# A change to a kernel

A Trainium2 kernel in raw Bass. Each change is traced through the code before it is run; then its result is given, and at the end why.

## The inputs

From the reference program:

~~~python
D_MODEL = 1024
BATCH = 1
SEQ = 1024
DEPTH = 1
DEC_BATCH = 8
DEC_SEQ = 4
PAST_LEN = 1024
PAGE_SIZE = 128
HEAD_DIM = 64
A_HEADS = 8
A_KV_HEADS = 2
A_GROUP = A_HEADS // A_KV_HEADS
IDX_HEADS = 8
IDX_DIM = 64
TOPK_MAX = 256
B_HEADS = 4
N_GROUPS = 3
DILATED_GROUPS = ((128, 1), (512, 4), (2048, 16))
MEM_TOKENS = 256
MEM_HEADS = 4
D_FF = ((8 * D_MODEL // 3 + 255) // 256) * 256
ROPE_THETA = 10000.0
RMS_EPS = 1e-6
BLOCK_Q = 128
A_Q = A_HEADS * HEAD_DIM
A_KV = A_KV_HEADS * HEAD_DIM
IDX_Q = IDX_HEADS * IDX_DIM
B_W = B_HEADS * HEAD_DIM
MEM_W = MEM_HEADS * HEAD_DIM
IN_SPLITS = (A_Q, A_KV, A_KV, IDX_Q, IDX_DIM, IDX_HEADS) + (B_W,) * (3 * N_GROUPS) + (D_MODEL, D_MODEL)
D_IN = sum(IN_SPLITS)
SPLIT_OFFSETS = tuple(int(c) for c in np.cumsum(IN_SPLITS)[:-1])
ATTN_SCALE = HEAD_DIM ** -0.5
IDX_SCALE = (IDX_HEADS * IDX_DIM) ** -0.5
kernel_name = "hybrid_dsa_dilated_gated_decoder_step"
~~~

The reference program's inputs, by name, type and shape:

~~~text
x_prompt: float32 [1, 1024, 1024]
x_sample: float32 [8, 4, 1024]
mem_prompt: float32 [1, 256, 1024]
cache_attn_kv: float32 [1, 80, 128, 2, 2, 64]
cache_idx_k: float32 [1, 80, 128, 64]
cache_win1_kv: float32 [1, 8, 128, 2, 4, 64]
cache_win2_kv: float32 [1, 8, 512, 2, 4, 64]
cache_win3_kv: float32 [1, 8, 1024, 2, 4, 64]
cache_mem_kv: float32 [1, 8, 256, 2, 4, 64]
page_table: int32 [8, 8]
g_mix: float32 [1, 1024]
w_in: float32 [1, 1024, 5704]
w_br_a: float32 [1, 512, 1024]
w_br_b: float32 [1, 256, 1024]
w_out: float32 [1, 1024, 1024]
g_mem: float32 [1, 1024]
w_mem_q: float32 [1, 1024, 256]
w_mem_kv: float32 [1, 1024, 512]
w_mem_o: float32 [1, 256, 1024]
g_ffn: float32 [1, 1024]
w_ffn_in: float32 [1, 1024, 5632]
w_ffn_out: float32 [1, 2816, 1024]
g_final: float32 [1024]
~~~

## The kernel

This version passes the check below. Parts that the changes do not touch are left out, as marked.

~~~python
import numpy as np
import concourse.bass as bass
from concourse import mybir
from contextlib import ExitStack
F32 = mybir.dt.float32
F32R = mybir.dt.float32r
I32 = mybir.dt.int32
ALU = mybir.AluOpType
ACT = mybir.ActivationFunctionType
AX = mybir.AxisListType.X
P = 128
D = 1024
# ... lines 13 to 15 left out
DB, DS = 8, 4
NS = DB * DS
# ... lines 18 to 23 left out
HD = 64
AH, AKV = 8, 2
IH = 8
BH = 4
# ... lines 28 to 42 left out
PICKED = -3.0e38
PICKED_BELOW = -2.0e38
NEG = -1.0e30
PROJ = [("qi", C_QI, 256, 4), ("qki", C_QI + 256, 328, 5), ("a0", 0, 384, 6), ("a1", 384, 384, 4)]
for _g in range(3):
    PROJ += [(f"b{_g}0", C_B + ZB * _g, 384, 6), (f"b{_g}1", C_B + ZB * _g + 384, 384, 2)]
GATES = [("gate", C_GATE + 384 * m, min(384, D_IN - C_GATE - 384 * m), 0) for m in range(6)]
COLS = PROJ + GATES
RAW = 2
NIDX = 2
STEPS = [(n, i, None) for n in range(len(PROJ)) for i in range(TILES)]
for _n in range(len(PROJ), len(COLS)):
    STEPS += [(_n, m, third) for m in range(COLS[_n][2] // P) for third in range(3)]
FIRST_STEP = [min(s for s, st in enumerate(STEPS) if st[0] == n) for n in range(len(COLS))] + [len(STEPS)]
SEL_TILES = list(range(TOPK // P, NT))
PAIRS = [(i, hp) for i in reversed(SEL_TILES) for hp in range(IH // 2)]
PAIR_AT = {FIRST_STEP[NIDX] + 1 + p: p for p in range(len(PAIRS))}
SAMPLE_FROM = FIRST_STEP[NIDX] + 2 + len(PAIRS)
PAGES_AT = {SAMPLE_FROM + 2 * b: b for b in range(DB + 1)}
SUM_AT = SAMPLE_FROM + 2 * DB + 2
EARLY = 8
GATE_FROM = FIRST_STEP[len(PROJ)]
WIN_UNITS = [(g, b) for g in range(3) for b in range(DB)]
WIN_RES = (1, DS, DS)
WIN_KEYS = (P, P, HD)
LOADS_AT = {}
for _u in range(len(WIN_UNITS)):
    LOADS_AT.setdefault(GATE_FROM + 3 * _u // 2 - 4, []).append(_u)
# ... lines 71 to 77 stand in the diff
for _i in SEL_TILES:
    SEL_OFF[_i] = _o
    _o += (_i + 1) * P
SEL_OFF["s"] = _o
NKS = PAST + NS
SEL_COLS = _o + NKS
def constants():
    c = {}
    c["ident"] = np.eye(P, dtype=np.float32)
    half = HD // 2
    inv = (10000.0 ** (-np.arange(half) / half)).astype(np.float32)
    pos = np.concatenate([np.arange(SEQ), PAST + np.tile(np.arange(DS), DB)]).astype(np.float32)
    ang = (pos[:, None] * inv[None, :]).astype(np.float32)
    cos, sin = np.cos(ang).astype(np.float32), np.sin(ang).astype(np.float32)
    rope = np.zeros((TP, 2 * HD), np.float32)
    rope[:T] = np.concatenate([cos, cos, -sin, sin], axis=1)
    c["rope"] = rope
    q, k = np.arange(P)[:, None], np.arange(P)[None, :]
    c["tri_idx"] = np.where(k <= q, 0.0, MASKED).astype(np.float32)
    cur = np.where(k <= q, 0.0, NEG)
    prev = np.where(k >= q, 0.0, NEG)
    two = np.where((k <= q) & (k // HD == q // HD), 0.0, NEG)
    c["att_mask"] = np.concatenate([prev, cur, two], axis=1).astype(np.float32)
    b, t = np.arange(NS) // DS, np.arange(NS) % DS
    c["new_idx"] = np.where((b[:, None] == b[None]) & (t[None] <= t[:, None]), 0.0, MASKED).astype(np.float32)
    r = np.arange(2 * P)
    c["row_sel"] = (r[:, None] // IH == np.arange(NS)[None]).astype(np.float32).reshape(2, P, NS).transpose(1, 0, 2).reshape(P, 2 * NS).copy()
    c["row_exp"] = (np.arange(NS)[:, None] == r[None] // IH).astype(np.float32)
    row = np.arange(P)
    c["head_mask"] = np.concatenate([(row[:, None] % AH // 4 == np.arange(AKV)[None]), (row[:, None] % BH == np.arange(BH)[None])],
                                    axis=1).astype(np.float32)
    qb, qt = row // 16, row // 4 % DS
# ... lines 110 to 117 left out
def alloc(nc, ctx):
# ... lines 119 to 123 left out
    def sem(name):
        handles.append(nc.alloc_semaphore(name))
        return handles[-1]
    ctx.callback(lambda: (nc.clear_and_free_semaphores(handles), nc.all_engine_barrier()))
    return sb, ps, sem
def project_and_select(nc, d, sel, spare):
    ctx = ExitStack()
    with ctx:
        sb, ps, sem = alloc(nc, ctx)
# ... lines 133 to 140 left out
        ident = sb("ident1", [P, P])
        rope = sb("rope", [P, TILES, 2 * HD])
        z = sb("z", [P, 3, 384])
        rot = sb("rot", [P, 2, 384])
        tri = spare
        qi_t = sb("qi_t", [P, 4, (NT - 2) * P])
        ki_t = sb("ki_t", [P, TP])
        wi = sb("wi", [P, TILES, IH])
        wi_s = sb("wi_s", [P, TILES, IH])
        relu = sb("relu", [P, 4, D])
        m8 = sb("m8", [P, 3, 8])
        pages = sb("pages", [1, DB * NPG], I32)
        new_idx = sb("new_idx", [NS, NS])
        row_sel = sb("row_sel", [P, 2, NS])
        w_rows = sb("w_rows", [P, 2])
        qis_row = sb("qis_row", [P, 2, HD])
        qis_t = sb("qis_t", [HD, 2, P])
        ki_page = gain[:, :].rearrange("p (u j e) -> p u j e", u=2, j=NPG)
        kis_t = x_in[0:HD, :, :]
        flat_relu, flat_qi, flat_rope, flat_rot = [x[:, :, :].rearrange("p a b -> p (a b)") for x in (relu, qi_t, rope, rot)]
        q_near = relu
        k_near = x_in
        k_new = relu[0:NS, 3, 0:3 * 256].rearrange("p (g c) -> p g c", g=3)
        v_new = relu[0:3 * NS, 3, 768:1024]
        q_exp = gain[:, 0:768].rearrange("p (g h e) -> p g h e", g=3, h=BH)
        q_near_t = ki_t[:, 0:768].rearrange("p (g c r) -> p g c r", g=3, c=2)
        k_new_t = ki_t[:, 768:960].rearrange("p (g c r) -> p g c r", g=3, c=2)
        q_near_row = ki_t[:, 960:1152].rearrange("p (g e) -> p g e", g=3)
        win = flat_rope[:, 0:512]
# ... lines 170 to 176 stand in the diff
        pz = ps("pz", [P, 2, 512])
        pt = ps("pt", [P, 2, 512])
        big = ps("big", [P, 2, 1024])
        s_const = sem("s_const")
        s_x = [sem(f"s_x{u}") for u in range(2)]
        s_raw = [sem(f"s_raw{u}") for u in range(RAW)]
        s_whi = sem("s_whi")
        s_wlo = sem("s_wlo")
        s_ssq = sem("s_ssq")
        s_mean = sem("s_mean")
        s_sqrt = sem("s_sqrt")
        s_dve = sem("s_dve")
        s_xn = sem("s_xn")
        s_xt = sem("s_xt")
        s_nhi = sem("s_nhi")
        s_nlo = sem("s_nlo")
        s_pad = sem("s_pad")
        s_z = sem("s_z")
        s_zev = sem("s_zev")
        s_pool = sem("s_pool")
        s_rot = sem("s_rot")
        s_store = [sem(f"s_store{u}") for u in range(3)]
        s_zt = sem("s_zt")
        s_ztev = sem("s_ztev")
        s_wi = sem("s_wi")
        s_wis = sem("s_wis")
        s_dot = sem("s_dot")
# ... lines 204 to 209 left out
        s_kptev = sem("s_kptev")
        s_sdot = sem("s_sdot")
        s_srelu = sem("s_srelu")
        s_qst = sem("s_qst")
        s_qstev = sem("s_qstev")
        s_wsel = sem("s_wsel")
        s_ssum = sem("s_ssum")
        s_snew = sem("s_snew")
        s_scs = sem("s_scs")
        s_max = sem("s_max")
        s_near = [sem(f"s_near{u}") for u in range(3)]
        s_knear = [sem(f"s_knear{u}") for u in range(2)]
        s_vnear = [sem(f"s_vnear{u}") for u in range(4)]
        s_new = sem("s_new")
        s_mul = sem("s_mul")
        s_half = sem("s_half")
        s_quart = sem("s_quart")
        s_logit = sem("s_logit")
        s_qexp = sem("s_qexp")
        s_newt = sem("s_newt")
        s_newev = sem("s_newev")
        s_newlog = sem("s_newlog")
        s_lt = sem("s_lt")
        s_soft = sem("s_soft")
        s_e = sem("s_e")
        s_diff = sem("s_diff")
        s_w = sem("s_w")
# ... lines 237 to 243 stand in the diff
            if b < 2:
                sp.wait_ge(s_xn, TILES)
            else:
                sp.wait_ge(s_kpt, b - 1)
            for j in range(NPG):
                pg = sp.value_load(pages[0:1, b * NPG + j:b * NPG + j + 1], min_val=0, max_val=d["n_phys"] - 1)
                sp.dma_start(ki_page[:, b % 2, j, :], d["cache_idx_k"][bass.ds(pg, 1), :, :].rearrange("a p e -> (a p) e")).then_inc(s_kpage[b % 2], 16)
        def unit_rows(g, b):
            c = d["cache_win"][g][b]
            if g == 0:
                return c[0:P, :].unsqueeze(1)
            v = c.rearrange("(j r) c -> j r c", r=GROUPS[g][1])
            return v[:, 0:DS, :]
        def tokens(x, k, i):
            return n_all[x][:, k * T + i * P:k * T + i * P + P]
        def w_half(n, j):
            _, c0, nc_, _ = COLS[n]
            return d["w_in"][0, 4 * P * j:4 * P * (j + 1), c0:c0 + nc_].rearrange("(k p) c -> p k c", p=P)
        def rows(i):
            return (i * P, NS if i == NT else P)
        def stores(s):
            n, i, third = STEPS[s]
            kind, c0, ncol, _ = COLS[n]
            u = s % 3
            if third is not None:
                f = c0 - C_GATE + i * P
                return [(d["gates"][f:f + P, third * THIRD:(third + 1) * THIRD], z[:, u, 0:THIRD])]
# ... lines 271 to 273 left out
            def add(dst, a, b):
                out.append((dst, z[0:r, u, a:b]))
            if kind == "qi" and samp:
                add(d["z_qi"][:, 0:256], 0, 256)
            if kind == "qki":
                add(d["new_idx_k_sample"] if samp else d["new_idx_k_prompt"][r0:r0 + r, :], 256, 320)
                if samp:
                    add(d["z_qi"][:, 256:512], 0, 256)
                    out.append((d["z_wi"], wi[0:NS, NT, :]))
# ... lines 283 to 306 left out
        for s in range(len(STEPS)):
            count[s % 3] += 16 * len(stores(s))
            stored.append(count[s % 3])
        stored_all = list(count)
        dots = [(i, 2 * hp + e) for i, hp in PAIRS for e in range(2)]
        with nc.Block() as block:
            @block.sync
            def _(sp):
# ... lines 315 to 323 left out
                def load_half(n, j):
# ... lines 325 to 328 left out
                    sp.dma_start(w_raw[:, f % RAW, :, 0:COLS[n][2]], w_half(n, j)).then_inc(s_raw[f % RAW], 16)
                def load_near(u):
                    g, b = WIN_UNITS[u]
# ... lines 332 to 337 left out
                    if u >= 3:
                        sp.wait_ge(s_logit, u - 2)
                    sp.dma_start(q_near[:, u % 3, :], d["z_qb"][g][b * DS:(b + 1) * DS, :].rearrange("t c -> (t c)").partition_broadcast(P)).then_inc(s_near[u % 3], 16)
# ... lines 341 to 343 left out
                    sp.dma_start(k_near[0:WIN_KEYS[g], u % 2, 0:WIN_RES[g] * 256].rearrange("p (r c) -> p r c", c=256),
                                 src[:, :, 0:256]).then_inc(s_knear[u % 2], 16)
                def load_new():
# ... lines 347 to 353 left out
                    for g in range(3):
# ... lines 355 to 357 left out
                        sp.dma_start(v_new[NS * g:NS * g + NS, :], new[:, 512:768]).then_inc(s_new, 16)
                def load_values(u):
                    g, b = WIN_UNITS[u]
                    if u == 2:
                        sp.wait_ge(s_mul, len(WIN_UNITS))
                    if u >= 4:
                        sp.wait_ge(s_read, u - 3)
                    src = unit_rows(g, b)
                    sp.dma_start(v_near[u % 4][0:WIN_KEYS[g], 0:WIN_RES[g] * 256].rearrange("p (r c) -> p r c", c=256),
# ... lines 367 to 394 left out
                for s in range(FIRST_STEP[NIDX], len(STEPS)):
# ... lines 396 to 401 left out
                    if s == GATE_FROM + 4:
# ... lines 403 to 406 left out
                    if n + 2 < len(COLS) and k in (3, 6):
                        load_half(n + 2, k // 3 - 1)
                for u in range(4, len(WIN_UNITS)):
# ... lines 410 to 413 left out
            def _(act):
                def split_hi(n, j):
                    f = 2 * n + j
                    w = COLS[n][2]
# ... lines 418 to 429 left out
                def hi_norm(i):
                    r0, r = rows(i)
                    act.wait_ge(s_xt, i + 1)
                    for u in range(2):
                        a = act.activation(n_hi[:, 4 * u:4 * u + 4, r0:r0 + r], big[:, i % 2, 512 * u:512 * u + 512].rearrange("p (k c) -> p k c", c=P)[:, :, 0:r], ACT.Copy)
                    a.then_inc(s_nhi, 1)
                def evac(s):
# ... lines 437 to 444 left out
                    w = COLS[n][2]
                    if COLS[n][0] == "qki":
# ... lines 447 to 464 left out
                def store(s):
# ... lines 466 to 470 left out
                    if COLS[n][0] == "qki":
# ... lines 472 to 474 left out
                def step(s):
# ... lines 476 to 479 left out
                    if n + 1 < len(COLS) and k in (min(2, last), min(5, last)):
# ... lines 481 to 505 left out
                    step(s)
                def relu_pair(p):
                    i, hp = PAIRS[p]
                    n = (i + 1) * P
                    for e in range(2):
                        j = 2 * p + e
                        act.wait_ge(s_dot, p + 1)
                        if j >= 4:
                            act.wait_ge(s_acc, j - 3)
                        act.activation(relu[:, j % 4, 0:n], big[:, e, 0:n], ACT.Relu).then_inc(s_relu, 1)
                def take_pages(b):
                    act.wait_ge(s_kpt, b + 1)
                    if b >= 2:
                        act.wait_ge(s_sdot, b - 1)
                    act.activation(kis_t[:, b % 2, :], pt[0:HD, :, :].rearrange("p a c -> p (a c)"), ACT.Copy).then_inc(s_kptev, 1)
                def take_new():
                    act.wait_ge(s_newt, 1)
                    act.activation(ki_t[:, 0:768], big[:, 0, 0:768], ACT.Copy)
                    act.activation(ki_t[:, 768:960], pt[:, 1, 0:6 * NS], ACT.Copy).then_inc(s_newev, 1)
                def exp_near():
                    act.wait_ge(s_soft, 1)
                    for g in range(3):
                        c, w = P * g, WIN_KEYS[g]
                        act.activation(probs[:, c:c + w], probs[:, c:c + w], ACT.Exp, scale=-1.0, bias=st[:, 2, g:g + 1], accum_out=st[:, 3, g:g + 1])
                        c = 384 + NS * g
                        e = act.activation(probs[:, c:c + NS], probs[:, c:c + NS], ACT.Exp, scale=-1.0, bias=st[:, 2, g:g + 1], accum_out=st[:, 4, g:g + 1])
                    e.then_inc(s_e, 1)
                    act.wait_ge(s_diff, 1)
# ... lines 534 to 542 stand in the diff
                    act.activation(srelu[:, u, 0:PAST], big[:, u, :], ACT.Relu).then_inc(s_srelu, 1)
                for s in range(FIRST_STEP[NIDX], len(STEPS)):
                    n, i, third = STEPS[s]
                    k = s - FIRST_STEP[n]
                    last = FIRST_STEP[n + 1] - FIRST_STEP[n] - 1
                    evac(s)
                    if n + 1 < len(COLS):
                        if last < 5:
                            if k == last:
                                split_hi(n + 1, 0)
                                split_hi(n + 1, 1)
                        elif k in (2, 5):
                            split_hi(n + 1, 0 if k == 2 else 1)
                    if s < FIRST_STEP[NIDX] + 2:
                        evac_t(s - 2)
                    if s in PAIR_AT:
                        relu_pair(PAIR_AT[s])
                    if s == SAMPLE_FROM - 1:
                        act.wait_ge(s_qst, 1)
                        act.activation(qis_t[:, :, :], pt[0:HD, 0, 0:2 * P].rearrange("p (a c) -> p a c", a=2), ACT.Copy).then_inc(s_qstev, 1)
                    if s in PAGES_AT:
                        b = PAGES_AT[s]
                        if b < DB:
                            take_pages(b)
                        if b in (4, 8):
                            relu_past(b // 4 - 1)
                    if s == SUM_AT - 1:
                        act.wait_ge(s_snew, 1)
                        for u in range(2):
                            a = act.activation(srelu[:, u, PAST:NKS], pt[:, 0, u * NS:(u + 1) * NS], ACT.Relu)
                        a.then_inc(s_srelu, 1)
                    if SUM_AT <= s < SUM_AT + 3:
                        c = s - SUM_AT
                        act.wait_ge(s_ssum, c + 1)
                        o = SEL_OFF["s"] + c * THIRD
                        act.activation(sel[0:NS, o:o + THIRD], pt[0:NS, 1, 0:THIRD], ACT.Copy).then_inc(s_scs, 1)
                    if s == NEW_AT:
                        take_new()
                    if s == LOGITS_AT + 1:
                        exp_near()
# ... lines 583 to 595 stand in the diff
                    f = 2 * n + j
                    w = COLS[n][2]
                    pool.wait_ge(s_whi, f + 1)
                    pool.tensor_tensor(w_lo[:, n % 2, 4 * j:4 * j + 4, 0:w], w_raw[:, f % RAW, :, 0:w],
                                       w_hi[:, n % 2, 4 * j:4 * j + 4, 0:w].bitcast(F32), ALU.subtract).then_inc(s_wlo, 1)
                done = [0]
                def rotate(s):
                    n, i, _ = STEPS[s]
                    nh = COLS[n][3]
                    u = s % 3
                    pool.wait_ge(s_zev, s + 1)
                    if s:
                        pool.wait_ge(s_rot, s)
                    zh = z[:, u, 0:nh * HD].rearrange("p (h a e) -> p h a e", h=nh, a=2)
                    a = rot[:, 0, 0:nh * HD].rearrange("p (h e) -> p h e", h=nh)
                    b = rot[:, 1, 0:nh * HD].rearrange("p (h a e) -> p h a e", h=nh, a=2)
                    cos = rope[:, i, 0:HD].unsqueeze(1).broadcast_to([P, nh, HD])
                    nsin = rope[:, i, HD:HD + 32].unsqueeze(1).broadcast_to([P, nh, 32])
                    psin = rope[:, i, HD + 32:2 * HD].unsqueeze(1).broadcast_to([P, nh, 32])
                    pool.tensor_tensor(a, z[:, u, 0:nh * HD].rearrange("p (h e) -> p h e", h=nh), cos, ALU.mult)
                    pool.tensor_tensor(b[:, :, 0, :], zh[:, :, 1, :], nsin, ALU.mult)
                    pool.tensor_tensor(b[:, :, 1, :], zh[:, :, 0, :], psin, ALU.mult).then_inc(s_pool, 1)
                    done[0] += 1
                    pool.wait_ge(s_pool, done[0])
                    add = pool.tensor_tensor(z[:, u, 0:nh * HD], rot[:, 0, 0:nh * HD], rot[:, 1, 0:nh * HD], ALU.add)
                    if COLS[n][0] == "qki":
                        add = pool.tensor_tensor(z[:, u, 320:384], rot[:, 0, 256:320], rot[:, 1, 256:320], ALU.add)
# ... lines 623 to 629 left out
                    n, i, _ = STEPS[s]
                    if i == 3:
                        split_lo(n + 1, 0)
                    if i == 6:
                        split_lo(n + 1, 1)
                    rotate(s)
                def products(u):
                    g, b = WIN_UNITS[u]
                    w, res = WIN_KEYS[g], WIN_RES[g]
                    x = q_near[0:w, u % 3, :]
                    k = k_near[0:w, u % 2, 0:res * 256].rearrange("p (t c) -> p t c", c=256)
                    pool.wait_ge(s_near[u % 3], 16 * (u // 3 + 1))
                    pool.wait_ge(s_knear[u % 2], 16 * (u // 2 + 1))
                    if g == 0:
                        k = k.broadcast_to([w, DS, 256])
                    if u:
                        pool.wait_ge(s_quart, u)
                    pool.tensor_tensor(x.rearrange("p (t c) -> p t c", c=256), k, x.rearrange("p (t c) -> p t c", c=256), ALU.mult).then_inc(s_mul, 1)
                    y = x.rearrange("p (r e) -> p r e", e=HD)
                    pool.wait_ge(s_mul, u + 1)
                    pool.tensor_tensor(y[:, :, 0:32], y[:, :, 0:32], y[:, :, 32:64], ALU.add).then_inc(s_half, 1)
                    pool.wait_ge(s_half, u + 1)
                    pool.tensor_tensor(y[:, :, 0:16], y[:, :, 0:16], y[:, :, 16:32], ALU.add).then_inc(s_quart, 1)
                u = 0
                for n in range(len(PROJ) + 1, len(COLS) + 1):
                    for j in range(2):
                        for _ in range(2):
                            if u < len(WIN_UNITS):
                                products(u)
                                u += 1
                        if n < len(COLS):
                            split_lo(n, j)
                    for _ in range(2):
# ... lines 663 to 668 stand in the diff
                def chain(ins):
                    own[0] += 1
                    ins.then_inc(s_dve, 1)
                    dve.wait_ge(s_dve, own[0])
                def mean(i):
                    r0, r = rows(i)
                    dve.wait_ge(s_ssq, i + 1)
                    dve.tensor_scalar(stat[0:r, i, 2:3], stat[0:r, i, 0:1], 1.0 / D, EPS, ALU.mult, ALU.add).then_inc(s_mean, 1)
                def normed(i):
                    r0, r = rows(i)
                    dve.wait_ge(s_sqrt, i + 1)
                    chain(dve.reciprocal(stat[0:r, i, 0:1], stat[0:r, i, 1:2]))
                    dve.scalar_tensor_tensor(out=x_in[0:r, i % 2, :], in0=x_in[0:r, i % 2, :], scalar=stat[0:r, i, 0:1],
                                             in1=gain[0:r, :], op0=ALU.mult, op1=ALU.mult).then_inc(s_xn, 1)
                def lo_norm(i):
                    r0, r = rows(i)
                    dve.wait_ge(s_nhi, i + 1)
                    for u in range(2):
                        a = dve.tensor_tensor(n_lo[:, 4 * u:4 * u + 4, r0:r0 + r],
                                              big[:, i % 2, 512 * u:512 * u + 512].rearrange("p (k c) -> p k c", c=P)[:, :, 0:r],
                                              n_hi[:, 4 * u:4 * u + 4, r0:r0 + r].bitcast(F32), ALU.subtract)
                    a.then_inc(s_nlo, 1)
                dve.wait_ge(s_const, 16 * 6)
                mean(0)
                normed(0)
                mean(1)
                normed(1)
# ... lines 696 to 752 left out
                for rnd in range(ROUNDS - len(WIN_UNITS)):
                    best(("s", 3, 2), rnd)
                for u, (g, b) in enumerate(WIN_UNITS):
                    best(("s", 3, 2), ROUNDS - len(WIN_UNITS) + u)
                    w = WIN_KEYS[g]
                    dve.wait_ge(s_quart, u + 1)
                    dve.tensor_reduce(logit_t[0:w, g, b * 16:b * 16 + 16], q_near[0:w, u % 3, :].rearrange("p (r e) -> p r e", e=HD)[:, :, 0:16],
                                      AX, ALU.add).then_inc(s_logit, 1)
                    if u == 6:
                        dve.wait_ge(s_new, 16 * 11)
                        for h in range(BH):
# ... lines 764 to 766 left out
                for g in range(3):
                    c, w = P * g, WIN_KEYS[g]
# ... lines 769 to 785 left out
                for g in range(3):
                    c, w = P * g, WIN_KEYS[g]
# ... lines 788 to 792 left out
            def _(pe):
                def turn_x(i):
# ... lines 795 to 799 left out
                    for k in range(KC):
                        t = pe.transpose(big[:, i % 2, k * P:k * P + r], x_in[0:r, i % 2, k * P:(k + 1) * P], ident[0:r, 0:r])
                    t.then_inc(s_xt, 1)
                def project(s):
                    n, i, third = STEPS[s]
                    w = COLS[n][2]
# ... lines 806 to 850 left out
                def dot_pair(p):
# ... lines 852 to 856 left out
                    for c in range(0, n, 512):
                        w = min(512, n - c)
                        for e in range(2):
                            lo = e * HD
                            m = pe.matmul(big[:, e, c:c + w], qi_t[lo:lo + HD, hp, (i - 2) * P:(i - 1) * P],
# ... lines 862 to 877 left out
                def dot_pages(b):
# ... lines 879 to 882 left out
                    for e in range(2):
                        m = pe.matmul(big[r:r + 32, u, 512 * e:512 * e + 512], qis_t[:, u, r:r + 32], kis_t[:, b % 2, 512 * e:512 * e + 512],
# ... lines 885 to 900 left out
                def turn_new():
                    pe.wait_ge(s_qexp, 1)
                    pe.wait_ge(s_scs, 3)
                    for g in range(3):
                        for c in range(2):
                            k = 2 * g + c
                            pe.transpose(big[:, 0, k * P:(k + 1) * P], q_exp[:, g, 2 * c:2 * c + 2, :].rearrange("p h e -> p (h e)"), ident[:, :])
                    for g in range(3):
                        for c in range(2):
                            k = NS * (2 * g + c)
                            t = pe.transpose(pt[:, 1, k:k + NS], k_new[:, g, c * P:(c + 1) * P], ident[0:NS, 0:NS])
                    t.then_inc(s_newt, 1)
                def dot_near_new():
                    pe.wait_ge(s_newev, 1)
                    for g in range(3):
                        for c in range(2):
                            m = pe.matmul(pt[:, 0, 384 + NS * g:384 + NS * g + NS], q_near_t[:, g, c, :], k_new_t[:, g, c, :], start=(c == 0), stop=(c == 1))
                def turn_logits():
                    pe.wait_ge(s_logit, len(WIN_UNITS))
                    for g in range(3):
                        w = WIN_KEYS[g]
                        t = pe.transpose(pt[:, 0, P * g:P * g + w], logit_t[0:w, g, :], ident[0:w, 0:w])
                    t.then_inc(s_lt, 1)
                def turn_probs():
                    pe.wait_ge(s_pn, 1)
                    for g in range(4):
                        w = (P, P, HD, 3 * NS)[g]
                        t = pe.transpose(big[0:w, 0, g * P:(g + 1) * P], probs[:, g * P:g * P + w], ident[:, :])
# ... lines 929 to 945 stand in the diff
                    if s == FIRST_STEP[NIDX]:
                        turn_z(s - 1)
                    if s in PAIR_AT:
                        dot_pair(PAIR_AT[s])
                    if s == SAMPLE_FROM - 1:
                        turn_sample()
                    if s in PAGES_AT:
                        b = PAGES_AT[s]
                        if b < DB:
                            turn_pages(b)
                        if b:
                            dot_pages(b - 1)
                    if s == SUM_AT - 1:
                        dot_new()
                    if SUM_AT <= s < SUM_AT + 3:
                        sum_heads(s - SUM_AT)
                    if s == NEW_AT:
                        turn_new()
                    if s == NEW_AT + 2:
                        dot_near_new()
                    if s == LOGITS_AT:
                        turn_logits()
                    if s == PROBS_AT:
# ... lines 969 to 974 stand in the diff
PAGED = 6
OBW = 264
def has_prev(g, u):
    return (g == 0 and u > 0) or (g == 1 and u % 2 == 1)
def block_rows(ap, g, u):
    dil = GROUPS[g][1]
    v = ap[0:SEQ, :].rearrange("(j r) c -> r j c", r=dil)
    if dil == 1:
        return [(0, v[0, u * P:(u + 1) * P, :])]
    if dil == 4:
        return [(0, v[u // 2, (u % 2) * P:(u % 2 + 1) * P, :])]
    return [(0, v[2 * u, :, :]), (64, v[2 * u + 1, :, :])]
SIDE = {3 + k: ("m", k, 0) for k in range(KC)}
SIDE.update({13: ("z", 0, 0), 14: ("z", 1, 0), 16: ("t", 0, 0), 17: ("t", 1, 0), 18: ("z", 0, 1), 20: ("z", 1, 1)})
SIDE_NO = {j: n + 1 for n, j in enumerate(sorted(SIDE))}
SIDE_OF = {SIDE[j]: SIDE_NO[j] for j in SIDE}
SPLIT_FROM = 8
def attend_window(nc, d, km_t, vm):
    ctx = ExitStack()
    with ctx:
        sb, ps, sem = alloc(nc, ctx)
        ident = sb("ident2", [P, P])
        masks = sb("masks2", [P, 3 * P])
        b_row = sb("b_row", [P, BR, ZB])
        qk_t = sb("qk_t", [P, 3, 4, P])
        ob_row = sb("ob_row", [P, OR, OBW])
        probs = sb("probs", [P, 3, 1024])
        probs_t = sb("probs_t", [P, 2, 1024])
# ... lines 1003 to 1037 left out
        for j in range(NB_J):
            turns[max(0, j - 1)].append(j)
        def width(j):
            return BH * (2 * P if has_prev(*B_JOBS[j]) else P)
# ... lines 1042 to 1045 left out
        with nc.Block() as block:
# ... lines 1047 to 1069 left out
            def _(act):
# ... lines 1071 to 1075 left out
                def exp(j):
                    act.wait_ge(s_sm, j + 1)
                    u, w = j % 3, width(j) // BH
                    for h in range(BH):
# ... lines 1080 to 1082 left out
                def take_probs(j):
# ... lines 1084 to 1086 left out
                    act.activation(probs_t[:, j % 2, 0:512], p_t[:, 0, 0:512], ACT.Copy).then_inc(s_ptA, 1)
# ... lines 1088 to 1105 left out
            def _(dve):
                def soft(j):
# ... lines 1108 to 1114 left out
                    w = width(j) // BH
                    m0 = 2 * P if a == 2 else (0 if has_prev(a, b) else P)
                    for h in range(BH):
# ... lines 1118 to 1122 left out
                def take_probs(j):
# ... lines 1124 to 1129 left out
                    dve.tensor_copy(probs_t[:, j % 2, 512:w], p_t[:, 1, 0:w - 512]).then_inc(s_ptD, 1)
# ... lines 1131 to 1157 left out
            def _(pe):
# ... lines 1159 to 1165 left out
                def logits(j):
# ... lines 1167 to 1171 left out
                    for h in range(BH):
# ... lines 1173 to 1204 left out
                def values(j):
# ... lines 1206 to 1217 left out
                    for h in range(BH):
                        for n, v in enumerate(slots):
                            m = pe.matmul(p_o[:, h * HD:(h + 1) * HD], probs_t[:, j % 2, c * P:(c + 1) * P],
# ... lines 1221 to 1239 left out
def fill_aux():
# ... lines 1241 to 1244 left out
    for i in range(NT):
# ... lines 1246 to 1254 left out
        for x, job in enumerate(jobs):
            AUX[a + min(b - a - 1, x * span // len(jobs))].append(job)
    for n in range(2 * NT):
        done = UNITS_TO[n // 2] + (n % 2 + 1) * (n // 2 + 1) - 1
        AUX[done + 3].append(("t", n // 2, n % 2))
        AUX[done + 4].append(("o", n // 2, n % 2))
# ... lines 1261 to 1268 left out
def attend_sparse(nc, d, sel, oa, kv_pages, early):
    ctx = ExitStack()
    with ctx:
        sb, ps, sem = alloc(nc, ctx)
        ident = sb("ident_a", [P, P])
# ... lines 1274 to 1290 left out
        o_row = sb("o_row", [P, 2, 256])
# ... lines 1292 to 1327 left out
        with nc.Block() as block:
            @block.sync
            def _(sp):
# ... lines 1331 to 1360 left out
                sp.dma_start(early["v_new"][0:NS, :], new[:, 640:768]).then_inc(s_early, 16)
# ... lines 1362 to 1413 left out
            def _(pool):
# ... lines 1415 to 1419 left out
                def keep_window(g, b):
                    dst = d["new_win_sample"][g]
                    keep = dst.shape[1] - DS
# ... lines 1423 to 1425 left out
                pool.memset(early["v_new"][:, :], 0.0)
                pool.memset(nm_row[:, :, 0:HD], 0.0).then_inc(s_set, 1)
                pool.wait_ge(s_set, 1)
                for g in range(3):
                    keep = d["new_win_sample"][g].shape[1] - DS
                    new = d["z_b"][g][SEQ:T, :].rearrange("(b t) c -> b t c", t=DS)
                    pool.dma_start(d["new_win_sample"][g][:, keep:keep + DS, :], new[:, :, 256:768]).then_inc(s_win, 16)
# ... lines 1433 to 1439 left out
            def _(dve):
                done = [0]
                def take(t):
# ... lines 1443 to 1448 left out
                    if kind == "t":
# ... lines 1450 to 1455 left out
                        dve.tensor_tensor(o_row[:, u, :].rearrange("p (h e) -> p h e", h=4), src[:, :, 0:HD],
# ... lines 1457 to 1499 left out
            def _(pe):
                def turn(t):
# ... lines 1502 to 1530 left out
                    else:
                        pe.wait_ge(s_tD, TAKEN_D[TURN_AT[("t", i, c)]])
                        for x in range(2):
                            m = pe.transpose(p_t[:, n % 2, x * P:(x + 1) * P], o_row[:, c, x * P:(x + 1) * P], ident[:, :])
# ... lines 1535 to 1592 left out
def attend_sample_a(nc, d, sel, oa, ob, kv_pages, spare, early):
    ctx = ExitStack()
    with ctx:
        sb, ps, sem = alloc(nc, ctx)
        ident, hmask, row_exp, q_row, k_new, v_new, pages = (early[x] for x in ("ident", "hmask", "row_exp", "q_row", "k_new", "v_new", "pages"))
        cb = sb("cb", [P, 3, NT, OBW])
        low = sb("low", [P, NT, 2, BH])
        ex = sb("ex", [P, 3, NT, BH])
        tot = sb("tot", [P, 3, NT, BH])
# ... lines 1602 to 1609 left out
        probs_t = sb("probs_t3", [P, 9, P])
        st = sb("st3", [P, 2, 6])
        o_half = sb("o_half", [P, 2, 2, HD])
        o_row = sb("o_row3", [NS, 512])
# ... lines 1614 to 1639 left out
        s_ptev = sem("b_ptev")
# ... lines 1641 to 1643 left out
        s_orow = sem("b_orow")
# ... lines 1645 to 1650 left out
        def weighted(eng, g, dst, half):
            n = cb[:, g, :, 0:256].rearrange("p i (h e) -> p i h e", h=BH)
            return [eng.tensor_tensor(dst[:, i, :].rearrange("p (h e) -> p h e", h=BH), n[:, i, :, :],
                                      ex[:, g, i, :].unsqueeze(2).broadcast_to([P, BH, HD]), ALU.mult) for i in range(HALF * half, HALF * (half + 1))][-1]
        with nc.Block() as block:
            @block.sync
            def _(sp):
# ... lines 1658 to 1670 left out
                sp.dma_start(o_row[:, :], d["o_s"]).then_inc(s_orow, 16)
            @block.scalar
            def _(act):
                act.activation(ob[0][:, :, SEQ:T], spare[:, 0:2 * NS].rearrange("p (c r) -> p c r", c=2), ACT.Copy).then_inc(s_obs, 1)
# ... lines 1675 to 1686 left out
                def weights(u):
# ... lines 1688 to 1690 left out
                    for c in range(3):
                        w = min(4, 9 - 4 * c)
                        act.wait_ge(s_pt, 3 * u + c + 1)
                        act.activation(probs_t[:, 4 * c:4 * c + w, :], p_t[:, c % 2, 0:w * P].rearrange("p (a c) -> p a c", c=P),
                                       ACT.Copy).then_inc(s_ptev, 1)
# ... lines 1696 to 1725 left out
            def _(dve):
# ... lines 1727 to 1789 left out
                dve.tensor_tensor(ob[1][:, :, SEQ:T], spare[:, 0:2 * NS].rearrange("p (c r) -> p c r", c=2), ob[0][:, :, SEQ:T].bitcast(F32), ALU.subtract)
# ... lines 1791 to 1794 left out
            def _(pe):
# ... lines 1796 to 1812 left out
                def score_half(b, c):
                    u, r = b // 4, 32 * (b % 4)
                    pe.wait_ge(s_ktev, 2 * b + c + 1)
                    m = pe.matmul(p_s[r:r + 32, c, :], q_t[:, u, r:r + 32], k_t[:, b % 2, 512 * c:512 * c + 512], start=False, stop=True,
                                  skip_group_check=True)
                    if c:
                        m.then_inc(s_qk, 1)
                def bias_and_new(u):
# ... lines 1821 to 1823 left out
                    for c in range(2):
                        pe.matmul(p_s[:, c, :], row_exp[:, u, :], bias[:, 512 * c:512 * c + 512], start=True, stop=False, skip_group_check=True)
                    pe.matmul(p_n[:, 0:NS], row_exp[:, u, :], bias[:, PAST:NKS], start=True, stop=False, skip_group_check=True)
                    pe.matmul(p_n[:, 0:NS], q_t[:, u, :], k_newt[:, :], start=False, stop=True, skip_group_check=True)
                def turn_rows(i):
# ... lines 1829 to 1833 left out
                    if i >= BETWEEN:
                        pe.wait_ge(s_ptev, 3 if i < 2 * BETWEEN else 6)
# ... lines 1836 to 1838 left out
                def values(u):
                    for c in range(3):
# ... lines 1841 to 1844 left out
                        if c == 2:
                            pe.wait_ge(s_ptev, 3 * u + 1)
# ... lines 1847 to 1849 left out
                    pe.wait_ge(s_ptev, 3 * u + 3)
                    if u:
                        pe.wait_ge(s_oh, u)
                    for b in range(4):
                        r = 32 * b
                        for k in range(9):
                            v = kv_of(4 * u + b)[:, k, P:2 * P] if k < NPG else v_new[:, :]
                            m = pe.matmul(p_o[r:r + 32, 0:P], probs_t[:, k, r:r + 32], v, start=(k == 0), stop=(k == 8))
# ... lines 1858 to 1872 left out
                pe.wait_ge(s_orow, 16)
                pe.wait_ge(s_sm, 2)
                for c in range(4):
                    t = pe.transpose(p_n[:, c * NS:(c + 1) * NS], o_row[:, c * P:(c + 1) * P], ident[0:NS, 0:NS])
                t.then_inc(s_ot, 1)
class InverseRoot:
    def __init__(self, name, sem, inv, p_sum, p_inv, ones, ident, st):
        self.inv, self.p_sum, self.p_inv, self.ones, self.ident, self.st = inv, p_sum, p_inv, ones, ident, st
        self.s_sum, self.s_mean, self.s_root, self.s_col, self.s_wide, self.s_inv = (sem(f"{name}_{x}") for x in ("sum", "mn", "root", "col", "wide", "inv"))
# ... lines 1882 to 1915 left out
        sb, ps, sem = alloc(nc, ctx)
        ident = sb("ident6", [P, P])
# ... lines 1918 to 2108 left out
def attend_mem(nc, d, km_t, vm, h_t, n, inv_in, inv_out, w_first, gains):
    ctx = ExitStack()
    with ctx:
        sb, ps, sem = alloc(nc, ctx)
        ident = sb("ident7", [P, P])
# ... lines 2114 to 2120 left out
        probs_t = sb("probs_t7", [P, 2, D])
        om_row = sb("om_row", [P, 2, 256])
        top = sb("top7", [P, 2, BH])
        den = sb("den7", [P, 4, BH])
        rden = sb("rden7", [P, 2, BH])
# ... lines 2126 to 2134 left out
        sq = probs_t[:, :, :].rearrange("p a b -> p (a b)")[:, 0:T].rearrange("p (a c) -> p a c", a=3)
# ... lines 2136 to 2193 left out
        with nc.Block() as block:
# ... lines 2195 to 2213 left out
            def _(act):
# ... lines 2215 to 2244 left out
                def sample_rows():
                    act.wait_ge(s_spv, 1)
                    for c in range(2):
                        for half in range(2):
                            r = HD * half
                            e = act.activation(om[0][r:r + HD, c, SEQ:T], p_o[r:r + HD, c * P + 2 * c + half:(c + 1) * P:BH], ACT.Copy)
                    e.then_inc(s_shi, 1)
                for it in range(LAST):
                    i = it - 2
                    if 0 <= i < NT:
# ... lines 2255 to 2257 left out
                        act.activation(probs_t[:, i % 2, 0:512], p_t[:, 0, :], ACT.Copy).then_inc(s_ptA, 1)
                    i = it - 1
                    if 0 <= i < NT:
# ... lines 2261 to 2263 left out
                        for h in range(BH):
# ... lines 2265 to 2303 left out
            def _(dve):
# ... lines 2305 to 2330 left out
                for c in range(2):
                    for half in range(2):
                        r = HD * half
                        e = dve.tensor_copy(q_bd[r:r + HD, c, 2 * c + half:P:BH], qm_t[r:r + HD, c, SEQ:T])
# ... lines 2335 to 2347 left out
                def sample_low():
                    dve.wait_ge(s_shi, 1)
                    for c in range(2):
                        for half in range(2):
                            r = HD * half
                            e = dve.tensor_tensor(om[1][r:r + HD, c, SEQ:T], p_o[r:r + HD, c * P + 2 * c + half:(c + 1) * P:BH],
                                                  om[0][r:r + HD, c, SEQ:T].bitcast(F32), ALU.subtract)
                    e.then_inc(s_slo, 1)
                for it in range(LAST):
                    i = it - 3
                    if 0 <= i < NT:
# ... lines 2359 to 2363 left out
                        dve.tensor_tensor(om_row[:, i % 2, :].rearrange("p (h e) -> p h e", h=BH), p_o[:, 0:256].rearrange("p (h e) -> p h e", h=BH),
                                          den[:, i % 4, :].unsqueeze(2).broadcast_to([P, BH, HD]), ALU.mult).then_inc(s_row, 1)
                    i = it - 2
                    if 0 <= i < NT:
# ... lines 2368 to 2370 left out
                        dve.tensor_copy(probs_t[:, i % 2, 512:1024], p_t[:, 1, :]).then_inc(s_ptD, 1)
# ... lines 2372 to 2402 left out
            def _(pe):
# ... lines 2404 to 2471 left out
                for it in range(LAST):
                    i = it
                    if i < NT:
# ... lines 2475 to 2477 left out
                        for h in range(BH):
# ... lines 2479 to 2502 left out
                    if 0 <= i < NT:
# ... lines 2504 to 2509 left out
                        for h in range(BH):
                            for a in range(2):
                                m = pe.matmul(p_o[:, h * HD:(h + 1) * HD], probs_t[:, i % 2, h * 256 + a * P:h * 256 + (a + 1) * P],
# ... lines 2513 to 2589 left out
        sb, ps, sem = alloc(nc, ctx)
        ident = sb("ident8", [P, P])
# ... lines 2592 to 3067 left out
def run_phases(nc, d):
    d["g_s"] = nc.dram_tensor("g_s", (DFF, T), F32).ap()
    with ExitStack() as outer:
        def on(stack, name, shape, dt=F32, side="left"):
            return stack.enter_context(nc.sbuf_tensor(name, shape, dt, side=side))
        with ExitStack() as mixers:
            with ExitStack() as choice:
                sel = on(choice, "sel", [P, SEL_COLS], side="right")
                spare = on(choice, "spare", [P, P], side="right")
                project_and_select(nc, d, sel, spare)
# ... lines 3078 to 3083 left out
                early = {x: on(choice, f"{x}_early", shape, side="right") for x, shape in
                         (("ident", [P, P]), ("hmask", [P, AKV + BH]), ("row_exp", [NS, 2, P]), ("q_row", [P, 2, HD]), ("k_new", [NS, P]), ("v_new", [P, P]))}
# ... lines 3086 to 3088 left out
                attend_sample_a(nc, d, sel, oa, ob, kv_pages, spare, early)
# ... lines 3090 to 3103 left out
_OUTS = [("y_prompt", (1, SEQ, D)), ("y_sample", (DB, DS, D)), ("new_kv_prompt", (1, 1, SEQ, 2, AKV, HD)),
         ("new_idx_k_prompt", (1, 1, SEQ, HD)), ("new_win1_prompt", (1, 1, 128, 2, BH, HD)),
         ("new_win2_prompt", (1, 1, 512, 2, BH, HD)), ("new_win3_prompt", (1, 1, SEQ, 2, BH, HD)),
         ("new_mem_kv_prompt", (1, 1, MEMT, 2, BH, HD)), ("new_kv_sample", (1, DB, DS, 2, AKV, HD)),
         ("new_idx_k_sample", (1, DB, DS, HD)), ("new_win1_sample", (1, DB, 128, 2, BH, HD)),
         ("new_win2_sample", (1, DB, 512, 2, BH, HD)), ("new_win3_sample", (1, DB, PAST + DS, 2, BH, HD))]
def build(nc, a, o):
# ... lines 3111 to 3134 left out
    d["z_qb"] = [scratch(f"z_qb{g}", (NS, BH * HD)) for g in range(3)]
# ... lines 3136 to 3157 left out
~~~

## The check

Each version is built for the chip and then run in the instruction-level simulator with its race detector on. The run must end, and the outputs must be finite and agree with the reference within bounds. A version can fail by a data race, a semaphore race, a deadlock, NaN or inf, wrong values, a read of memory that it has not written, or a refusal by the build. The simulator fills memory that was never written with NaN and refuses most reads of bytes that still belong to an earlier tile.

## Change 1, to the kernel above

~~~diff
--- before.py
+++ after.py
@@ -71,7 +71,7 @@
 NEW_AT, LOGITS_AT, PROBS_AT = GATE_FROM + 24, GATE_FROM + 37, GATE_FROM + 40
 READ_AT = {}
 for _u in range(len(WIN_UNITS)):
-    READ_AT.setdefault(GATE_FROM + 41 + 7 * _u // len(WIN_UNITS), []).append(_u)
+    READ_AT.setdefault(GATE_FROM + 41 + 6 * _u // len(WIN_UNITS), []).append(_u)
 TURNS = [s for s in range(FIRST_STEP[NIDX]) if STEPS[s][0] or STEPS[s][1] in SEL_TILES]
 SEL_OFF = {}
 _o = 0
@@ -170,7 +170,9 @@
         probs = flat_rope[:, 512:1024]
         hmask = flat_rope[:, 1024:1024 + AKV + BH]
         st = flat_rope[:, 1032:1032 + 36].rearrange("p (a b) -> p a b", b=3)
-        probs_t = flat_rot[:, 0:512].rearrange("p (g c) -> p g c", c=P)
+        probs_new = flat_rot[0:3 * NS, 0:P]
+        spread = [flat_relu[:, 0:256], flat_relu[:, 256:1312], flat_relu[:, 1312:2368]]
+        o_row = flat_rope[:, 512:768]
         logit_t = flat_qi[:, 2048:2048 + 3 * P].rearrange("p (g c) -> p g c", c=P)
         v_near = [flat_qi[:, 0:1024], flat_qi[:, 1024:2048], x_in[:, 0, :], x_in[:, 1, :]]
         srelu = relu[:, :, :].rearrange("p a b -> p (a b)")[:, 0:2 * NKS].rearrange("p (u c) -> p u c", u=2)
@@ -237,7 +239,10 @@
         s_pn = sem("s_pn")
         s_pt = sem("s_pt")
         s_ptev = sem("s_ptev")
+        s_clear = sem("s_clear")
         s_read = sem("s_read")
+        s_orow = sem("s_orow")
+        s_ocol = sem("s_ocol")
         s_spare = sem("s_spare")
         s_rep = sem("s_rep")
         def load_pages(sp, b):
@@ -534,9 +539,17 @@
                     act.activation(st[:, 6, :], st[:, 5, :], ACT.Exp).then_inc(s_w, 1)
                 def take_probs():
                     act.wait_ge(s_pt, 1)
-                    act.activation(probs_t[:, 0:2, :], big[:, 0, 0:256].rearrange("p (g c) -> p g c", c=P), ACT.Copy)
-                    act.activation(probs_t[0:HD, 2, :], big[0:HD, 0, 256:384], ACT.Copy)
-                    act.activation(probs_t[0:3 * NS, 3, :], big[0:3 * NS, 0, 384:512], ACT.Copy).then_inc(s_ptev, 1)
+                    act.wait_ge(s_clear, 1)
+                    act.activation(probs_new, big[0:3 * NS, 0, 384:512], ACT.Copy)
+                    for half in range(2):
+                        act.activation(spread[0].rearrange("p (q x) -> p q x", q=4)[:, :, 48 * half:48 * half + 16],
+                                       big[:, 0, 0:P].rearrange("p (q x) -> p q x", q=4)[:, :, 16 * half:16 * half + 16], ACT.Copy)
+                    for g in range(1, 3):
+                        w = WIN_KEYS[g]
+                        for q in range(4):
+                            e = act.activation(spread[g][0:w, 256 * q:256 * q + 288].rearrange("p (t x) -> p t x", x=36)[:, :, 0:BH],
+                                               big[0:w, 0, g * P + 32 * q:g * P + 32 * q + 32].rearrange("p (t h) -> p t h", h=BH), ACT.Copy)
+                    e.then_inc(s_ptev, 1)
                 def relu_past(u):
                     act.wait_ge(s_sdot, 4 * u + 4)
                     act.wait_ge(s_acc, len(dots))
@@ -583,13 +596,15 @@
                     if s == PROBS_AT:
                         take_probs()
                     store(s - 2)
+                act.wait_ge(s_read, len(WIN_UNITS))
+                act.activation(o_row, big[:, 1, 0:256], ACT.Copy).then_inc(s_orow, 1)
                 for s in range(len(STEPS) - 2, len(STEPS)):
                     store(s)
-                act.wait_ge(s_read, len(WIN_UNITS))
+                act.wait_ge(s_ocol, 1)
                 for c in range(2):
                     for half in range(2):
                         r = HD * half
-                        act.activation(spare[r:r + HD, NS * c:NS * c + NS], big[r:r + HD, 1, 512 * c + 2 * c + half:512 * c + P:BH], ACT.Copy)
+                        act.activation(spare[r:r + HD, NS * c:NS * c + NS], big[r:r + HD, 0, P * c + 2 * c + half:P * (c + 1):BH], ACT.Copy)
             @block.gpsimd
             def _(pool):
                 def split_lo(n, j):
@@ -663,6 +678,8 @@
                         if u < len(WIN_UNITS):
                             products(u)
                             u += 1
+                pool.wait_ge(s_logit, len(WIN_UNITS))
+                pool.memset(flat_relu[:, 0:2368], 0.0).then_inc(s_clear, 1)
             @block.vector
             def _(dve):
                 own = [0]
@@ -929,17 +946,16 @@
                     t.then_inc(s_pt, 1)
                 def read_values(u):
                     g, b = WIN_UNITS[u]
-                    w, reads = WIN_KEYS[g], DS * BH // WIN_RES[g]
+                    w = WIN_KEYS[g]
+                    row = 32 * (b // 2)
                     if u == 0:
                         pe.wait_ge(s_ptev, 1)
-                        for c in range(2):
-                            pe.matmul(big[:, 1, 512 * c:512 * c + P], v_new[:, c * P:(c + 1) * P], probs_t[0:3 * NS, 3, :], start=True, stop=False, skip_group_check=True)
+                        pe.matmul(big[:, 1, 0:256], probs_new, v_new, start=True, stop=False, skip_group_check=True)
                     pe.wait_ge(s_vnear[u % 4], 16 * (u // 4 + 1))
                     for t in range(WIN_RES[g]):
-                        col = b * DS * BH + t * BH
-                        for c in range(2):
-                            m = pe.matmul(big[:, 1, 512 * c + col:512 * c + col + reads], v_near[u % 4][0:w, t * 256 + c * P:t * 256 + (c + 1) * P],
-                                          probs_t[0:w, g, col:col + reads], start=False, stop=True, skip_group_check=True)
+                        x = 32 * (b * WIN_RES[g] + t)
+                        m = pe.matmul(big[row:row + 32, 1, 0:256], spread[g][0:w, x:x + 32], v_near[u % 4][0:w, t * 256:(t + 1) * 256],
+                                      start=False, stop=True, skip_group_check=True)
                     m.then_inc(s_read, 1)
                 for s in range(FIRST_STEP[NIDX], len(STEPS)):
                     project(s)
@@ -969,6 +985,10 @@
                         turn_probs()
                     for u in READ_AT.get(s, []):
                         read_values(u)
+                pe.wait_ge(s_orow, 1)
+                for c in range(2):
+                    t = pe.transpose(big[:, 0, c * P:(c + 1) * P], o_row[:, c * P:(c + 1) * P], ident[:, :])
+                t.then_inc(s_ocol, 1)
 B_JOBS = [(g, u) for g in range(3) for u in range(NT)]
 NB_J = len(B_JOBS)
 BR, OR = 16, 5
~~~

### Trace

1. The hunks, in order.
- `READ_AT`: factor 7 becomes 6, which moves the PE steps of `read_values`.
- `probs_t` (rot columns 0:512) goes. In come `probs_new` (rot, 96 partitions, 0:128), `spread` (relu 0:256, 256:1312, 1312:2368) and `o_row` (rope 512:768).
- Semaphores `s_clear`, `s_orow` and `s_ocol` are new.
- `take_probs` scatters probabilities from `big[:, 0]` into `spread`.
- The ACT tail copies `big[:, 1, 0:256]` to `o_row`, stores the last two steps, waits `s_ocol`, then reads `big[:, 0]`.
- The Pool tail waits `s_logit` 24 and zeroes relu 0:2368.
- `read_values` swaps operands: probabilities are stationary, values are moving, and output goes to `big[row:row + 32, 1, 0:256]`.
- The PE tail transposes `o_row` into `big[:, 0]`.

2. `READ_AT`. `6 * _u // 24` equals `_u // 4`: units 0-3 at GATE_FROM+41, 4-7 at +42, 20-23 at +46. The gates cover 2048 columns, 16 chunks by 3 thirds, so the steps run +0 to +47. Every key is inside the PE loop, and unit order is kept. Slot `u % 4` is reloaded after `s_read` reaches u-3, and unit u is the first to need that load, so each load needs only an earlier unit. Lines 410 to 413 of the SP loop are left out; nothing printed makes those loads wait on stores.

3. Do the new views fit? `relu` is 4*1024 = 4096 columns and spread ends at 2368. `k_new` and `v_new` start at column 3072 or later, so they are clear of it. `flat_rope` holds 9*128 = 1152 columns; `o_row` 512:768 lies over probs columns 0:256 and clear of hmask at 1024. `probs_new` fits in 768 columns of rot. No allocation grows.

4. Who used relu 0:2368 last? It is `q_near`, slots 0-2. Loads into it are waited for by Pool in `products` (`s_near`), and the last reader is the vector `tensor_reduce` that increments `s_logit`. The Pool memset follows `pool.wait_ge(s_logit, len(WIN_UNITS))`, and reaching 24 implies `s_quart` 24 as well. Pool cores are not a barrier among themselves, but this semaphore chain covers every product. Older srelu readers finished before q_near was loaded there, a path the change leaves alone.

5. Is the memset ordered with ACT's scatter? `act.wait_ge(s_clear, 1)` stands before the first write, and the memset's completion raises it. Pool issues the memset after its last `split_lo`, so no later duty sits behind it. It waits only for vector reductions, which `turn_logits` on PE also needs. No cycle forms.

6. Scatter for group 0: destination blocks of 64, at 64q + 48*half, width 16. `read_values` for b = 2q+half takes x = 32b = 64q+32*half. Inside the 32 columns the nonzero part starts at 16*half. Unit b=0: columns 0:16. b=3: x=96, data at 112 = 64+48. b=7: x=224, data at 240:256, the end of spread[0]. Source column 32q+16*half is 16b. All agree.

7. Groups 1 and 2: the view 256q:256q+288 has eight pitches of 36, with 4 columns each. For b=2q+half and residue t the reader's block is x = 32(4b+t) = 256q+128*half+32t, and the wanted offset is 16*half+4t, in total 256q+144*half+36t = 256q+36(4*half+t). First: 0. Middle, b=3, t=2: 448+24 = 472 = 256+36*6. Last, b=7, t=3: 992+28 = 1020 = 768+252, ending 1024. The view reaches 1056, exactly the width. Writes of successive q end at 256(q+1), so they do not overlap. Source `g*P + 32q + 4*tt` is column 16b+4t. Could a block carry another unit's data? Blocks are 32 wide at multiples of 32 and data start 256q+36tt lies in block 8q+tt, at offset 4tt up to 28, so each block holds just one run of four.

8. Are all operands written? Stationary `spread[g][0:w, x:x+32]` is zeros plus the scatter; w=64 for group 2 matches the rows `turn_probs` wrote. Moving `v_near[u % 4][0:w, t*256:(t+1)*256]` is loaded and waited for through `s_vnear`. `probs_new` [96,128] against `v_new` [96,256] gives 128 by 256, half a bank of fp32.

9. PSUM bits. Everything accumulates in columns 0:256 of the first bank of `big[:, 1]`. The first matmul has start=True with 128 output rows, so it clears and sets all four quadrants. Per the Trainium skill's PSUM page, a matmul without first_mm adds where the bit is set. The others write row 32*(b//2), a whole quadrant at 0, 32, 64 or 96, with start=False. Each adds its 16 or 4 rows and exact zeros elsewhere. Nothing else on PE restarts that bank between; the projections shown use other tiles for these steps, though the body of `project` is left out. Operands start at partition 0, so all sit on the lowest row tile; K of 96, 128 and 64 brings no second row tile.

10. Does PE wait for the scatter? Unit 0 waits `s_ptev` 1, raised by the last of ACT's copies. ACT is strict FIFO, the last increment following the earlier ones. That same wait frees `big[:, 0]`, which the tail transposes overwrite.

11. ACT tail. `s_read` 24 comes from the last matmul; matmuls complete in program order by the skill's TensorE page, so the bank is final and PE idle on it. `o_row` overwrites probs columns last read by `turn_probs`, whose `s_pt` ACT has already waited for. PE waits `s_orow`, transposes, and `s_ocol` admits ACT's reads of `big[:, 0]`. The two engines alternate on banks.

12. Could the moved wait deadlock? Stores of steps 46 and 47 now follow `s_read` 24. PE's project(47) needs slots released by ACT evacuations already in the loop; z slot of step 47 was stored as step 44 inside the loop. Reads of units 20-23 come at +46 and need loads only. Nothing printed needs stores 46 or 47 first.

13. Final layout. `big[:, 1]` rows are 16b+4t+h, columns 64h+e. Transpose c puts dimension 128c+p on partition p and the row index in columns P*c onward. ACT reads partitions 64*half.., columns P*c+2c+half step 4: head 2c+half, 32 elements, matching `NS`. Last case c=1, half=1: 131:256:4, 32 elements. `spare` receives the same layout as before, and partition starts 0 and 64 are equal on both sides.

14. Stale names: `probs_t` and `reads` appear nowhere else in the shown part of this function. The semaphore names are fresh in the printed list; lines 204 to 209 are left out. Memset on Pool to SBUF and fp32 transposes into fp32 PSUM are legal.

15. Weighing: no fault was found. The riskiest access is the scatter into recycled `q_near` bytes, closed by `pool.wait_ge(s_logit, len(WIN_UNITS))` with `act.wait_ge(s_clear, 1)`; next is quadrant accumulation, closed by the 128-row start=True matmul. The forecast is that the version passes.

Verdict before the run: it passes the check (chance of passing: 88 in 100).

### Result

The version deadlocked.

~~~text
DeadlockException: Deadlock detected!
simulate(): machine quiescent with 53 timeline(s) still parked — deadlock:
  core 0 I-1203: parked on SemWait { wait: SyncWait { sync_type: semaphore, id: 172, ant_name: Some("s_read"), wait_mode: sem_ge_imm, wait_value: Some(1), wait_reg: None }, receive_overhead_ns: 0 }
  core 0 I-2318: parked on SemWait { wait: SyncWait { sync_type: semaphore, id: 171, ant_name: Some("s_clear"), wait_mode: sem_ge_imm, wait_value: Some(1), wait_reg: None }, receive_overhead_ns: 8 }
  core 0 I-3277: parked on SemWait { wait: SyncWait { sync_type: semaphore, id: 105, ant_name: Some("s_whi"), wait_mode: sem_ge_imm, wait_value: Some(32), wait_reg: None }, receive_overhead_ns: 35 }
[cut]
~~~

## Trying a fix

The printed part of the message, cut after three waits, shows `s_whi` at 32, `s_clear` at 1 and `s_read` at 1. The first is Pool in `split_lo(15, 1)`, where `f` is 31. ACT supplies that count with `split_hi(15, 1)` at k 5 of column group 14, step GATE_FROM+41. ACT is held one step earlier, at PROBS_AT = GATE_FROM+40, by the added `act.wait_ge(s_clear, 1)`. Pool's added memset raises `s_clear` only after that last `split_lo`: a cycle. `s_read` 1 is SP's `load_values(4)`, a follower. A repair must place the memset before `split_lo(15, 1)` but after all reductions. Six products per pass bring `u` to 24 at the end of n = 14, so the memset fits there and keeps its `s_logit` wait.

~~~diff
--- before.py
+++ after.py
@@ -679,6 +679,7 @@
                             products(u)
                             u += 1
-                pool.wait_ge(s_logit, len(WIN_UNITS))
-                pool.memset(flat_relu[:, 0:2368], 0.0).then_inc(s_clear, 1)
+                    if n == len(COLS) - 2:
+                        pool.wait_ge(s_logit, len(WIN_UNITS))
+                        pool.memset(flat_relu[:, 0:2368], 0.0).then_inc(s_clear, 1)
             @block.vector
             def _(dve):
~~~

At the end of pass 14 all 24 products are issued, so the vector reductions can reach `s_logit` 24 without either half of `split_lo(15, ...)`. PE already needs that count at GATE_FROM+37, before column group 15 starts at +45. `s_clear` then needs no ACT step after +40, and the memset is still issued once. The remaining risk is a left-out vector wait, or a fault in the scatter, accumulation or tail that the deadlock hid; passing remains likely. Chance of passing: 86 in 100.

The patched version passed the check.

The run confirms that the memset's place after `split_lo(15, 1)` closed the cycle; the patched version was not run on a chip. The patch cures it and keeps the whole change. `split_lo(15, 0)` now waits for `s_logit` 24 too; between the two halves of `split_lo(15, ...)` would also serve. The try's "must" holds only while the memset stays on Pool and ACT's wait stays at `PROBS_AT`; it does not rule out other repairs. That `load_values(4)` is the parked call rests partly on left-out lines 410 to 413.

## Why change 1 failed

The rule comes from the code and the message: in-order instruction streams with a circular semaphore wait never progress. Before the change the printed `take_probs` waited only for `s_pt`, so ACT reached its last `split_hi` without anything from the end of Pool's stream. A chip would hang too; the Trainium skill's page on debugging hangs lists an unsatisfiable set of waits as a cause.

The trace in hindsight. Step 5 is wrong. It says "Pool issues the memset after its last `split_lo`, so no later duty sits behind it", which is true of the code, and concludes "No cycle forms", which is false. It looked at what follows the memset on Pool, not at what precedes it, and claimed that it "waits only for vector reductions". Step 2 had already counted the 48 gate steps, so only the split schedule was left to place. Step 12 asked the deadlock question about the delayed stores at the tail, not about the new `s_clear` wait in the middle of ACT's loop. The address arithmetic of steps 6, 7 and 13 recounts correctly, and the patched version keeps those lines. Step 15 named the `s_logit` and `s_clear` pair as closing the riskiest access; that holds for the race and misses the deadlock.

To carry over. When a change makes one engine wait mid-loop for an instruction appended to another engine's stream, list every wait ahead of that instruction and place each producer by step number against the new wait. A producer that the waiting engine issues after the new wait, in the same step or a later one, closes a cycle; so does one on another engine that itself needs such a producer.
